# A change to a kernel

A Trainium2 kernel in raw Bass. Each change is traced through the code before it is run; then its result is given, and at the end why.

## The inputs

From the reference program:

~~~python
D_MODEL = 1024
BATCH = 1
SEQ = 512
DEPTH = 1
CONV_WIDTH = D_MODEL
CONV_K = 3
HEAD_DIM = 64
N_Q_HEADS = 8
N_KV_HEADS = 2
GQA_GROUP = N_Q_HEADS // N_KV_HEADS
WINDOW = 128
BLOCK = WINDOW
ROPE_THETA = 10000.0
Q_WIDTH = N_Q_HEADS * HEAD_DIM
KV_WIDTH = N_KV_HEADS * HEAD_DIM
D_FF = 2816
FFN_CONV_K = 3
EPS = 1e-5
IN_SIZES = (CONV_WIDTH, CONV_WIDTH, CONV_WIDTH, Q_WIDTH, KV_WIDTH, KV_WIDTH, D_MODEL, D_MODEL)
IN_WIDTH = sum(IN_SIZES)
IN_SPLITS = tuple(int(c) for c in np.cumsum(IN_SIZES)[:-1])
N_SB_HEADS = 8
N_FOX_HEADS = 8
SB_WIDTH = N_SB_HEADS * HEAD_DIM
FOX_WIDTH = N_FOX_HEADS * HEAD_DIM
MIX_WIDTH = SB_WIDTH + FOX_WIDTH
IN_WIDTH_2 = 3 * SB_WIDTH + 3 * FOX_WIDTH + N_FOX_HEADS
BLOCK_Q = 128
N_MOD = 9
EPS_2 = 1e-6
_drawn_inputs = setup_inputs
def setup_inputs(seed=0):
    out = dict(first_inputs(seed))
    for name, value in second_inputs(seed + 1).items():
        if name != "x":
            out[name + "_2"] = value
    return out
def setup_inputs(seed=0):
    import zlib
    import numpy as np
    out = dict(_drawn_inputs(seed))
    spreads = {}
    factors = {'b_attn_out': 4.341,
     'sinks': 5.548,
     'norm_ffn_w': 3.777,
     'ffn_conv_b': 5.4,
     'b_mod_2': 3.639,
     'g_ffn1_2': 6.342,
     'g_mix_2': 4.565,
     'g_q_2': 8.0,
     'g_k_2': 8.0,
     'g_ffn2_2': 7.942}
    for name, (base, spread) in spreads.items():
        noise = np.random.default_rng([zlib.crc32(name.encode()), seed]).standard_normal(out[name].shape)
        drawn = base * np.exp(spread * noise) if base else spread * noise
        out[name] = jnp.asarray(drawn.astype(out[name].dtype))
    for name, factor in factors.items():
        out[name] = (out[name] * factor).astype(out[name].dtype)
    return out
~~~

## The kernel

This version passes the check below. Parts that the changes do not touch are left out, as marked.

~~~python
from contextlib import ExitStack
import numpy as np
import concourse.bass as bass
from concourse import mybir
from concourse.alu_op_type import AluOpType as ALU
ACT = mybir.ActivationFunctionType
F32 = mybir.dt.float32
F32R = mybir.dt.float32r
I32 = mybir.dt.int32
AX_X = mybir.AxisListType.X
P = 128
SEQ = 512
TB = SEQ // P
D_MODEL = 1024
KC = D_MODEL // P
# ... lines 16 to 20 left out
IN1 = dict(cb=0, cc=1024, cx=2048, q=3072, k=3584, v=3712, gc=3840, ga=4864)
IN2 = dict(sq=0, sk=512, sv=1024, fq=1536, fk=2048, fv=2560, ff=3072)
N_FOX = 8
# ... lines 24 to 31 stand in the diff
ROPE_THETA = 10000.0
TWO_PI = 6.283185307179586
# ... lines 34 to 50 left out
AUX = 7
# ... lines 52 to 59 left out
VEC = {}
# ... lines 61 to 63 left out
        VEC[_name] = _r
# ... lines 65 to 70 left out
U = {}
def stage_units(name, strips):
    U[name] = len(UNITS)
# ... lines 74 to 79 left out
def ffn_units(name, a, a0, b, b0, down):
    t0 = 0
    for part, tiles in enumerate(FF_PARTS):
        stage_units((name, "up", part), [s for t in range(t0, t0 + tiles) for s in ((a, a0 + t * P, 0, KC), (b, b0 + t * P, 0, KC))])
        stage_units((name, "down", part), [(down, t * P, t0, tiles) for t in range(KC)])
        t0 += tiles
ffn_units(0, "w_ffn_up", 0, "w_ffn_up", D_FF, "w_ffn_down")
ffn_units(1, "w1_gate_2", 0, "w1_up_2", 0, "w1_down_2")
stage_units("gate_f", [("w_in_2", IN2["ff"] + N_FOX - P, 0, KC)])
stage_units("proj", [("w_in_2", IN2[s] + t * P, 0, KC) for names in (("sq", "sk", "sv"), ("fq", "fk", "fv")) for t in range(4) for s in names])
# ... lines 90 to 97 stand in the diff
        Y_FILL[_f, _p] = 16 + _f * FF_TILES + sum(FF_PARTS[:_p])
def constants():
# ... lines 100 to 121 left out
def two_blocks(nc, d, out):
    ctx = ExitStack()
    with ctx:
        def sb(name, shape, dt=F32, stack=ctx):
            return stack.enter_context(nc.sbuf_tensor(name, shape, dt))
        def sem(name):
            return ctx.enter_context(nc.semaphore(name))
# ... lines 129 to 135 left out
        vec = sb("vec", [P, 3 * P])
# ... lines 137 to 139 left out
        ones = sb("ones", [P, P])
# ... lines 141 to 145 left out
        small = sb("small", [P, 40])
        sink_c = sb("sink_c", [P, N_SWA_HEADS])
        bf_c = sb("bf_c", [P, N_FOX])
        mod = sb("mod", [P, MOD_TILES])
        gains = sb("gains", [P, 6 * KC])
# ... lines 151 to 156 stand in the diff
        u_hi = sb("u_hi", [P, KC, SEQ], F32R)
        u_lo = sb("u_lo", [P, KC, SEQ], F32R)
        with ExitStack() as r1:
            heads = sb("heads", [P, 6, SEQ], F32, r1)
            fq, fk, nf = (sb(n, [P, SEQ], F32, r1) for n in ("fq", "fk", "nf"))
# ... lines 162 to 183 left out
        with ExitStack() as r3:
            mod_acc = sb("mod_acc", [P, MOD_TILES, P], F32, r3)
# ... lines 186 to 201 left out
        ps = ctx.enter_context(nc.psum_tensor("ps", [P, 8, SEQ], F32))
        att = (att_a, att_b)
        raw_in = [sem(f"raw_in{n}") for n in range(SLOTS)]
        hi_cut, lo_cut, unit_done = sem("hi_cut"), sem("lo_cut"), sem("unit_done")
        bank_read = [sem(f"bank_read{n}") for n in range(2)]
        const_in, x_landed, vec_landed, pos_landed, row_landed = (
            sem(n) for n in ("const_in", "x_landed", "vec_landed", "pos_landed", "row_landed"))
        x_turned, x_set, vec_turned, vec_set = (sem(n) for n in ("x_turned", "x_set", "vec_turned", "vec_set"))
        pool_set, const_set, tables_set = sem("pool_set"), sem("const_set"), sem("tables_set")
# ... lines 211 to 217 stand in the diff
            sem(n) for n in ("rotated", "roped", "v_turned", "v_set", "k_copied", "kv_set"))
        q_hi_set, q_lo_set, v_hi_set, v_lo_set = (sem(n) for n in ("q_hi_set", "q_lo_set", "v_hi_set", "v_lo_set"))
        w_scored, w_peak, w_exped, w_prob, w_turned, w_valued, w_out = (
            sem(n) for n in ("w_scored", "w_peak", "w_exped", "w_prob", "w_turned", "w_valued", "w_out"))
        p_hi_set, p_lo_set = sem("p_hi_set"), sem("p_lo_set")
# ... lines 223 to 229 stand in the diff
        st_q_hi, st_q_lo, st_v_hi = (sem(n) for n in ("st_q_hi", "st_q_lo", "st_v_hi"))
        at_scored, at_valued, at_out, p_cut, pt_hi = (sem(n) for n in ("at_scored", "at_valued", "at_out", "p_cut", "pt_hi"))
        sb_soft, sb_kept, sb_masked, sb_later, sb_exped = (sem(n) for n in ("sb_soft", "sb_kept", "sb_masked", "sb_later", "sb_exped"))
        head_sq, head_total, head_root, head_normed = (sem(n) for n in ("head_sq", "head_total", "head_root", "head_normed"))
        fx_peak, fx_exped, fx_prob, fx_turned = (sem(n) for n in ("fx_peak", "fx_exped", "fx_prob", "fx_turned"))
        out_turned, out_copied, out_written = sem("out_turned"), sem("out_copied"), sem("out_written")
        def vcol(name, k=0):
            return vec[:, VEC[name] + k:VEC[name] + k + 1]
        def bank(b):
            return ps[:, b, :]
        def ubank(u):
            return ps[:, 3 if u == U["w_o"] + 2 else u % 2, :]
# ... lines 242 to 244 left out
            return w.rearrange("(k p) n -> p k n", p=P)[:, k0:k0 + n_k, c:c + P]
        def tri(banks, j):
# ... lines 247 to 253 stand in the diff
        w_mod = d["w_mod_2"][0]
        out_tok = out[0].rearrange("(t p) n -> p t n", p=P)
        GAIN = {"mix": lambda c: vcol("norm_mix_w", c), "ffn0": lambda c: vcol("norm_ffn_w", c)}
        SHIFT = {"mix": None, "ffn0": None}
# ... lines 258 to 268 stand in the diff
            for tb in range(TB):
                e.dma_start(x_in[:, tb, :], x_tok[:, tb, :]).then_inc(x_landed, 16)
            for u in range(N_UNITS):
# ... lines 272 to 279 stand in the diff
                    else:
                        e.wait_ge(mod_taken, m - MOD_RING + 1)
                    e.dma_start(mod_raw[m % MOD_RING][:, :], w_mod[k * P:(k + 1) * P, s0:s0 + D_MODEL]).then_inc(mod_in[m % MOD_RING], 16)
        def scalar(e):
            own = [0]
            def after_own(ins):
                ins.then_inc(act_own, 1)
                own[0] += 1
                e.wait_ge(act_own, own[0])
# ... lines 289 to 297 left out
            def squares(which, ready):
                n0 = SQ[which] * KC
                for c in range(KC):
                    ready(c)
                    if n0 + c >= 2:
                        e.wait_ge(summed, n0 + c - 1)
                    e.activation(t_b[c % 2][:, :], x[:, c, :], ACT.Square).then_inc(squared, 1)
            def root(which):
                e.preload_act_table_set(LN_EXP)
# ... lines 307 to 315 stand in the diff
                n0 = [FILL[n] for n in ("mix", "ffn0", "ffn1", "mix2", "ffn2")].index(f) * KC
                for c in range(KC):
                    e.wait_ge(normed, n0 + c + 1)
                    e.activation(u_hi[:, c, :], t_b[c % 2][:, :], ACT.Identity,
                                 bias=SHIFT[which](c) if SHIFT[which] else 0.0).then_inc(u_hi_set, 1)
            def residual(u0, which=None):
                for c in range(KC):
                    u = u0 + c
                    cut_hi(u + 2)
                    if which:
                        e.wait_ge(bank_read[u % 2], u // 2 + 1)
                        if c >= 2:
                            e.wait_ge(summed, SQ[which] * KC + c - 1)
                        e.activation(t_b[c % 2][:, :], x[:, c, :], ACT.Square).then_inc(squared, 1)
# ... lines 330 to 336 left out
            e.dma_start(pos32.bitcast(I32), d["positions"].broadcast_to([P, SEQ])).then_inc(pos_landed, 16)
            e.dma_start(sink_c[:, :], d["sinks"].broadcast_to([P, N_SWA_HEADS])).then_inc(row_landed, 16)
            e.dma_start(bf_c[:, :], d["b_f_2"].broadcast_to([P, N_FOX])).then_inc(row_landed, 16)
            for c in range(KC):
                e.wait_ge(x_turned, c + 1)
                e.activation(x[:, c, :], bank(2 + c % 4), ACT.Copy).then_inc(x_set, 1)
            squares("mix", lambda c: e.wait_ge(x_set, c + 1))
            e.wait_ge(vec_set, 3)
# ... lines 345 to 351 stand in the diff
                table = (sin_t, cos_t)[n]
                e.activation(table, table, ACT.Sin).then_inc(tables_set, 1)
            for c in range(6):
                u = U["qkv"] + c
                cut_hi(u + 2)
                e.wait_ge(unit_done, u + 1)
# ... lines 358 to 363 left out
                e.activation(dst, ubank(u), ACT.Identity, bias=vcol("b_in", IN1["q"] // P + c)).then_inc(bank_read[u % 2], 1)
            e.wait_ge(v_turned, 1)
            e.activation(v1[:, :, :], bank(6).rearrange("p (t n) -> p t n", n=P), ACT.Copy).then_inc(v_set, 1)
            for kv in range(2):
                e.wait_ge(k_copied, 2)
                e.activation(k1[:, kv, :], bank(2 + kv), ACT.Copy).then_inc(kv_set, 1)
# ... lines 370 to 441 left out
            def ffn(f, last=None):
                for part, tiles in enumerate(FF_PARTS):
                    u0 = U[f, "up", part]
                    y0 = Y_FILL[f, part]
                    for t in range(tiles):
                        j = t % 2
                        g = sum(FF_PARTS[:part]) + t
                        u = u0 + 2 * t
                        cut_hi(u + 2)
                        e.wait_ge(unit_done, u + 1)
                        e.wait_ge(y_lo_set, y0 + t - 1)
                        if f == 0:
                            e.activation(t_a[j][:, 2:2 + SEQ], ubank(u), ACT.Copy).then_inc(bank_read[u % 2], 1)
                            e.wait_ge(hidden_pre, KC + g + 1)
                            e.activation(t_b[j][:, :], t_b[j][:, :], ACT.Silu).then_inc(hidden_act, 1)
                        else:
                            if t < 2:
                                e.wait_ge(u_lo_set, (FILL[f"ffn{f}"] + 1) * KC)
                            e.activation(t_b[j][:, :], ubank(u), ACT.Silu).then_inc(bank_read[u % 2], 1)
                        cut_hi(u + 3)
                        e.wait_ge(bank_read[(u + 1) % 2], (u + 1) // 2 + 1)
                        e.activation(y_hi[:, t, :], t_b[j][:, :], ACT.Copy).then_inc(y_hi_set, 1)
                    if part < 2:
                        residual(U[f, "down", part])
# ... lines 466 to 478 stand in the diff
            def stage_q(q_src, n0):
                for h in range(2):
                    rows = slice(HEAD_DIM * h, HEAD_DIM * (h + 1))
                    e.activation(q_hi[rows, h, :], q_src[rows, :], ACT.Copy, scale=SCALE).then_inc(st_q_hi, 1)
# ... lines 483 to 488 left out
            def take_v(i):
                u = p0 + 3 * i + 2
                e.wait_ge(unit_done, u + 1)
# ... lines 492 to 512 left out
            def fox_exp(i, n):
# ... lines 514 to 516 left out
                for b in range(TB):
                    j = TB - 1 - b
                    ins = e.activation(att[n][:, TRI_OFF[j]:TRI_OFF[j] + TRI_N[j]], tri(slot_banks(i, n), j), ACT.Exp,
                                       bias=nm[:, b:b + 1], accum_out=den[:, b:b + 1])
# ... lines 521 to 532 left out
            def roots(i, t):
# ... lines 534 to 537 left out
                for c in range(2):
                    e.activation(t_b[c][:, :], t_b[c][:, :], ACT.Exp, scale=-0.5).then_inc(head_root, 1)
# ... lines 540 to 544 left out
            def take_q(i):
                u = p0 + 3 * i
                e.wait_ge(unit_done, u + 1)
                e.activation(fq[:, :], ubank(u), ACT.Copy).then_inc(bank_read[u % 2], 1)
            def fill_head(c):
                e.activation(u_hi[:, c, :], heads[:, c, :], ACT.Copy).then_inc(u_hi_set, 1)
            u = U["gate_f"]
            cut_hi(p0 + 2)
            e.wait_ge(unit_done, u + 1)
            e.wait_ge(u_lo_set, (FILL["mix2"] + 1) * KC)
# ... lines 555 to 561 stand in the diff
            stage_k_both(ubank(p0 + 1))
            e.wait_ge(f_sum, 1)
            after_own(e.activation(fe, fa, ACT.Abs))
            after_own(e.activation(fe, fe, ACT.Exp, scale=-1.0))
# ... lines 566 to 572 stand in the diff
            for i in range(N_SB):
                u = p0 + 3 * (i + 1)
# ... lines 575 to 577 left out
                if i + 1 < N_SB:
                    e.wait_ge(unit_done, u + 1)
# ... lines 580 to 585 left out
                if i + 1 < N_SB:
                    e.wait_ge(unit_done, u + 2)
# ... lines 588 to 601 left out
            for i in range(N_SB, N_STEPS):
# ... lines 603 to 612 left out
                if last:
                    fox_cut(i, 1)
                    e.wait_ge(at_valued, 2 * i + 2)
                    e.activation(u_hi[:, i, :], bank(slot_banks(i, 0)[0]), ACT.Copy).then_inc(u_hi_set, 1)
# ... lines 617 to 629 left out
                if i + 2 == N_STEPS:
                    e.activation(u_hi[:, i, :], bank(slot_banks(i, 0)[0]), ACT.Copy).then_inc(u_hi_set, 1)
                else:
                    e.activation(heads[:, i, :], bank(slot_banks(i, 0)[0]), ACT.Copy).then_inc(at_out, 1)
                stage_v(i + 1)
                if i + 2 == N_STEPS:
# ... lines 636 to 642 stand in the diff
                if c < KC:
                    cut_hi(u0 + c + 2)
                if c:
                    dst = out_sb[:, c - 1, :]
                    e.wait_ge(out_turned, c)
                    e.activation(dst, bank(2 + (c - 1) % 4), ACT.Copy).then_inc(out_copied, 1)
        def vector(e):
            own = [0]
            def after_own(ins):
                ins.then_inc(dve_own, 1)
                own[0] += 1
                e.wait_ge(dve_own, own[0])
            cut = [0]
            def cut_lo(u):
                if u >= N_UNITS or u < cut[0]:
                    return
                assert u == cut[0]
                cut[0] += 1
                n_k = UNITS[u][3]
                e.wait_ge(hi_cut, u + 1)
                e.tensor_tensor(w_lo[u % SLOTS][:, 0:n_k, :], w_raw[u % SLOTS][:, 0:n_k, :], f32(w_hi[u % SLOTS][:, 0:n_k, :]), ALU.subtract).then_inc(lo_cut, 1)
# ... lines 664 to 669 stand in the diff
                    e.tensor_copy(ssum[:, :], t_b[0][:, :]).then_inc(summed, 1)
                else:
                    e.wait_ge(summed, n)
                    e.tensor_tensor(ssum[:, :], ssum[:, :], t_b[c % 2][:, :], ALU.add).then_inc(summed, 1)
            def norm(which, first_unit):
                f = FILL[which]
                order = [FILL[n] for n in ("mix", "ffn0", "ffn1", "mix2", "ffn2")].index(f)
                n0 = order * KC
                def low(c):
                    e.wait_ge(u_hi_set, f * KC + c + 1)
                    if SHIFT[which] is None:
                        e.tensor_tensor(u_lo[:, c, :], t_b[c % 2][:, :], f32(u_hi[:, c, :]), ALU.subtract).then_inc(u_lo_set, 1)
                    else:
                        e.scalar_tensor_tensor(out=u_lo[:, c, :], in0=t_b[c % 2][:, :], scalar=SHIFT[which](c), in1=f32(u_hi[:, c, :]),
                                               op0=ALU.add, op1=ALU.subtract).then_inc(u_lo_set, 1)
                cut_lo(first_unit + 2)
                e.wait_ge(rstd_set, SQ[which] + 1)
                e.wait_ge(summed, SQ[which] * KC + KC)
                for c in range(KC):
                    if c >= 2:
                        low(c - 2)
                        e.wait_ge(u_lo_set, f * KC + c - 1)
                    e.scalar_tensor_tensor(out=t_b[c % 2][:, :], in0=x[:, c, :], scalar=GAIN[which](c), in1=rstd[:, :],
                                           op0=ALU.mult, op1=ALU.mult).then_inc(normed, 1)
                low(KC - 2)
                low(KC - 1)
            def residual(u0, gain=None, which=None):
                for c in range(KC):
# ... lines 698 to 714 stand in the diff
                if k == 0:
                    e.tensor_scalar(acc, r, c_act[:, 0:1], None, ALU.mult).then_inc(mod_taken, 1)
                else:
                    e.wait_ge(mod_taken, m)
                    e.scalar_tensor_tensor(out=acc, in0=r, scalar=c_act[:, k:k + 1], in1=acc, op0=ALU.mult, op1=ALU.add).then_inc(mod_taken, 1)
            def conv(dst, src, w_col, last_sem, bias=None):
                if bias is None:
                    after_own(e.tensor_scalar(dst, src[:, 2:2 + SEQ], w_col(2), None, ALU.mult))
# ... lines 723 to 725 left out
                e.scalar_tensor_tensor(out=dst, in0=src[:, 0:SEQ], scalar=w_col(0), in1=dst, op0=ALU.mult, op1=ALU.add).then_inc(last_sem, 1)
            e.wait_ge(const_in, 16)
            e.wait_ge(pool_set, 3)
# ... lines 729 to 845 left out
            for t in range(KC):
# ... lines 847 to 857 left out
                e.tensor_tensor(y_lo[:, t, :], t_b[j][:, :], f32(y_hi[:, t, :]), ALU.subtract).then_inc(y_lo_set, 1)
            e.wait_ge(silu_c_set, 1)
            residual(U["mix_out"], None, "ffn0")
            def ffn(f, gain=None, last=None, final=False):
                for part, tiles in enumerate(FF_PARTS):
                    u0 = U[f, "up", part]
                    y0 = Y_FILL[f, part]
                    for t in range(tiles):
                        j = t % 2
                        g = sum(FF_PARTS[:part]) + t
                        u = u0 + 2 * t
                        cut_lo(u + 2)
                        if f == 0:
                            e.wait_ge(bank_read[u % 2], u // 2 + 1)
                            conv(t_b[j][:, :], t_a[j], lambda tap: vcol("ffn_conv_w", tap * FF_TILES + g), hidden_pre, vcol("ffn_conv_b", g))
                        cut_lo(u + 3)
                        e.wait_ge(unit_done, u + 2)
                        if f == 0:
                            e.wait_ge(hidden_act, g + 1)
                        else:
                            e.wait_ge(bank_read[u % 2], u // 2 + 1)
# ... lines 879 to 922 stand in the diff
            def stage_q(q_src, n0):
                e.wait_ge(st_q_hi, n0 + 2)
                for h in range(2):
                    rows = slice(HEAD_DIM * h, HEAD_DIM * (h + 1))
                    ins = e.scalar_tensor_tensor(out=q_lo[rows, h, :], in0=q_src[rows, :], scalar=SCALE, in1=f32(q_hi[rows, h, :]),
                                                 op0=ALU.mult, op1=ALU.subtract)
# ... lines 929 to 988 left out
            def normalise(t):
                for c, (dst, g) in enumerate(((fq, "g_q_2"), (fk, "g_k_2"))):
                    e.wait_ge(head_root, 2 * t + c + 1)
                    e.scalar_tensor_tensor(out=dst[:, :], in0=dst[:, :], scalar=vcol(g, t), in1=t_b[c][:, :],
                                           op0=ALU.mult, op1=ALU.mult).then_inc(head_normed, 1)
# ... lines 994 to 997 left out
            def fill_head(pos):
                c = HEAD_ORDER[pos]
                e.wait_ge(u_hi_set, FILL["heads"] * KC + pos + 1)
                e.tensor_tensor(u_lo[:, c, :], heads[:, c, :], f32(u_hi[:, c, :]), ALU.subtract).then_inc(u_lo_set, 1)
# ... lines 1002 to 1006 left out
            e.tensor_tensor(fa.rearrange("p (t n) -> p t n", n=N_FOX), bank(6).rearrange("p (t n) -> p t n", n=P)[:, :, P - N_FOX:P],
                            bf_c[:, :].unsqueeze(1).broadcast_to([P, TB, N_FOX]), ALU.add).then_inc(f_sum, 1)
            e.wait_ge(f_log, 1)
# ... lines 1010 to 1016 stand in the diff
            for i in range(N_SB):
# ... lines 1018 to 1038 left out
            for i in range(N_SB, N_STEPS):
# ... lines 1040 to 1059 left out
                if i + 2 == N_STEPS:
                    for pos in range(4):
                        fill_head(pos)
                    e.wait_ge(u_hi_set, FILL["heads"] * KC + 5)
                    e.tensor_tensor(u_lo[:, i, :], bank(slot_banks(i, 0)[0]), f32(u_hi[:, i, :]), ALU.subtract).then_inc(u_lo_set, 1)
# ... lines 1065 to 1069 left out
            norm("ffn2", U[2, "up", 0])
            ffn(2, lambda c: factor(2, c))
        def gpsimd(e):
            e.memset(ones[:, :], 1.0).then_inc(pool_set, 1)
            e.memset(t_a[0][:, 0:2], 0.0).then_inc(pool_set, 1)
            e.memset(t_a[1][:, 0:2], 0.0).then_inc(pool_set, 1)
            for t in (q_hi, q_lo, v_hi, v_lo):
# ... lines 1077 to 1083 stand in the diff
            for t in (k_hi, k_lo):
                e.memset(f32(t[:, 1, :]), 0.0).then_inc(pool_set, 1)
            for m in range(2 * N_SB):
                a = att[m % 2]
                e.wait_ge(sb_kept, m + 1)
                for j in range(TB):
                    blk = a[:, TRI_OFF[j]:TRI_OFF[j] + P]
                    ins = e.affine_select(out=blk, in_=blk, compare_op=ALU.is_gt, fill=0.0, base=0, pattern=[[1, P]], channel_multiplier=-1)
                    if j != 2:
# ... lines 1093 to 1099 stand in the diff
                    e.wait_ge(aux_set, 2)
                e.tensor_copy(k_hi[rows, h, :], nf[rows, :]).then_inc(aux_set, 1)
                e.wait_ge(aux_set, 2 * h + 1)
                e.tensor_tensor(k_lo[rows, h, :], nf[rows, :], f32(k_hi[rows, h, :]), ALU.subtract).then_inc(aux_set, 1)
            for t in range(N_STEPS - N_SB):
                e.wait_ge(at_scored, 2 * (N_SB + t))
                for h, rows in ((0, slice(HEAD_DIM, HEAD_DIM + N_FOX)), (1, slice(0, N_FOX))):
                    c = C_IDENT + (rows.start + 2 * t + h)
                    e.wait_ge(aux_set, 4 + 2 * t + h)
                    e.tensor_copy(q_hi[rows, h, :], consts[rows, c:c + 1].broadcast_to([N_FOX, SEQ])).then_inc(aux_set, 1)
# ... lines 1110 to 1114 left out
        def tensor(e):
            def mm(out_, lhsT, rhs, start, stop=True, skip=False):
                return e.matmul(out_, lhsT, rhs, start=start, stop=stop, skip_group_check=skip)
            def turn(out_, in_, n=P):
                return e.transpose(out_, in_, consts[0:n, C_IDENT:C_IDENT + n])
# ... lines 1120 to 1134 left out
            def keep_busy(n, b=2):
                for _ in range(n):
                    mm(ps[:, b, 0:2 * P], ones_r[:, :], mask_win[:, :], True, True)
# ... lines 1138 to 1150 left out
            def total(which):
                e.wait_ge(summed, (SQ[which] + 1) * KC)
                mm(bank(AUX), ones[:, :], ssum[:, :], True, True).then_inc(total_done, 1)
# ... lines 1154 to 1249 left out
            for c in range(KC):
                unit(U["mix_out"] + c, y_act, (y_lo_set, Y_FILL["merge"]) if c == 0 else None)
            def ffn(f):
                for part, tiles in enumerate(FF_PARTS):
                    if part == 0:
                        unit_pair(U[f, "up", 0], u_act, (u_lo_set, FILL[f"ffn{f}"] * KC))
                    for t in range(2 if part == 0 else 0, 2 * tiles):
# ... lines 1257 to 1286 stand in the diff
            fl = gate[:, 2 * NF:3 * NF]
            def project_v(i):
                e.wait_ge(proj_v, i + 1)
                for tb in range(TB):
                    ins = turn(ps[:, (p0 + 3 * i + 2) % 2, tb * P:(tb + 1) * P], v_t[:, tb * P:(tb + 1) * P])
# ... lines 1292 to 1330 left out
            def head_totals(i, t):
# ... lines 1332 to 1335 left out
                for c in range(2):
                    e.wait_ge(head_sq, 2 * t + c + 1)
                    mm(bank(slot_banks(i, 0)[1 + c]), consts[:, C_HEADS:C_HEADS + P], t_b[c][:, :], True, True).then_inc(head_total, 1)
            def open_strip(c):
# ... lines 1340 to 1343 left out
                for pos in range(KC - 1):
                    e.wait_ge(u_lo_set, FILL["heads"] * KC + pos + 1)
                    head_product(u, pos)
            def head_product(u, pos):
                k, w = HEAD_ORDER[pos], u % SLOTS
                return three(ubank(u), (w_hi[w][:, k, :], w_lo[w][:, k, :]), (u_hi[:, k, :], u_lo[:, k, :]), pos == 0, pos == KC - 1)
# ... lines 1350 to 1356 stand in the diff
            unit(p0 + 2, u_act)
            e.wait_ge(f_exp, 1)
            for tb in range(TB):
                dst = ps[:, 6, tb * N_FOX:(tb + 1) * N_FOX]
                for t in range(tb + 1):
                    ins = mm(dst, consts[:, C_TRIU:C_TRIU + P] if t == tb else ones[:, :], fl[:, t * N_FOX:(t + 1) * N_FOX], t == 0, t == tb)
# ... lines 1363 to 1369 stand in the diff
            for i in range(N_STEPS):
                u = p0 + 3 * (i + 1)
# ... lines 1372 to 1374 left out
                        e.wait_ge(bank_read[u_qk % 2], u_qk // 2 + 1)
# ... lines 1376 to 1383 stand in the diff
                elif last:
                    e.wait_ge(u_lo_set, FILL["heads"] * KC + 5)
# ... lines 1386 to 1421 left out
            u0 = U[2, "down", 2]
# ... lines 1423 to 1453 left out
~~~

## The check

Each version is built for the chip and then run in the instruction-level simulator with its race detector on. The run must end, and the outputs must be finite and agree with the reference within bounds. A version can fail by a data race, a semaphore race, a deadlock, NaN or inf, wrong values, a read of memory that it has not written, or a refusal by the build. The simulator fills memory that was never written with NaN and refuses most reads of bytes that still belong to an earlier tile. The race detector takes semaphore waits and drains, with what follows from them, as order. Queue order serves between TensorE's matmuls and transposes, except in the row-tile case below; on another engine it does not order a compute instruction's write after an earlier compute instruction's read, whatever the distance. It also counts as data races, when nothing orders them, two engines on one PSUM bank and 32-partition quadrant, reads included; two matmuls from different row tiles of one tiling mode into one bank and quadrant; and two Pool instructions in which different Q7 cores both read or both write the same 16 partitions, the cores being counted from each operand's start partition. A wait on an engine's compute instruction covers its earlier compute instructions. Most reads of SBUF or PSUM bytes last written under another tensor's name are refused, padding included.

## Change 1, to the kernel above

~~~diff
--- before.py
+++ after.py
@@ -24,8 +24,9 @@
 N_MOD = 9
 MOD_TILES = N_MOD * KC
 MOD_CHUNKS = N_MOD * KC
-MOD_RING = 3
-MOD_LAG = 3
+MOD_RING = 5
+MOD_GROUPS = ((0, 20), (20, 36), (36, 56), (56, 72))
+MOD_BANKS = [(t1 - t0) // 4 for t0, t1 in MOD_GROUPS]
 EPS1 = 1e-5
 EPS2 = 1e-6
 MASKED = -1e30
@@ -90,8 +91,13 @@
 stage_units("w_o", [("w_o_2", t * P, 0, KC) for t in range(KC)])
 ffn_units(2, "w2_gate_2", 0, "w2_up_2", 0, "w2_down_2")
 N_UNITS = len(UNITS)
+MOD_AT = {}
+for _u in range(U["mix_out"] + 2, U[0, "down", 2]):
+    _m = sum(map(len, MOD_AT.values()))
+    MOD_AT[_u] = list(range(_m, min(_m + (2 if 0 <= _u - U[0, "down", 0] < KC else 1), MOD_CHUNKS)))
+assert sum(map(len, MOD_AT.values())) == MOD_CHUNKS
 FILL = {"mix": 0, "ffn0": 1, "ffn1": 2, "mix2": 3, "heads": 4, "ffn2": 5}
-SQ = {"mix": 0, "ffn0": 1, "final": 2, "ffn1": 3, "mix2": 4, "ffn2": 5}
+SQ = {"mix": 0, "ffn0": 1, "ffn1": 2, "mix2": 3, "ffn2": 4}
 Y_FILL = {"conv": 0, "merge": 8}
 for _f in range(3):
     for _p in range(3):
@@ -151,6 +157,8 @@
         c_act = sb("c_act", [P, KC])
         ssum = sb("ssum", [P, SEQ])
         rstd = sb("rstd", [P, SEQ])
+        ssum_b = sb("ssum_b", [P, SEQ])
+        w2e = sb("w2e", [P, KC])
         t_a = [sb(f"t_a{n}", [P, SEQ + 2]) for n in range(2)]
         t_b = [sb(f"t_b{n}", [P, SEQ]) for n in range(2)]
         sb("align", [P, 112])
@@ -211,7 +219,8 @@
         angle_set, silu_c_set = sem("angle_set"), sem("silu_c_set")
         act_own, dve_own, pe_own = sem("act_own"), sem("dve_own"), sem("pe_own")
         squared, summed, total_done, rstd_set = (sem(n) for n in ("squared", "summed", "total_done", "rstd_set"))
-        normed, u_hi_set, u_lo_set, x_updated = (sem(n) for n in ("normed", "u_hi_set", "u_lo_set", "x_updated"))
+        normed, u_hi_set, u_lo_set = (sem(n) for n in ("normed", "u_hi_set", "u_lo_set"))
+        summed_b, plain_total, plain_root, x_final = (sem(n) for n in ("summed_b", "plain_total", "plain_root", "x_final"))
         hidden_set, y_hi_set, y_lo_set, hidden_act = (sem(n) for n in ("hidden_set", "y_hi_set", "y_lo_set", "hidden_act"))
         hidden_pre = sem("hidden_pre")
         rotated, roped, v_turned, v_set, k_copied, kv_set = (
@@ -223,7 +232,7 @@
         o_hi_set, o_lo_set, gated, g_set, ga_set, at_set = (
             sem(n) for n in ("o_hi_set", "o_lo_set", "gated", "g_set", "ga_set", "at_set"))
         mod_in = [sem(f"mod_in{n}") for n in range(MOD_RING)]
-        mod_taken, mod_turned, mod_set = sem("mod_taken"), sem("mod_turned"), sem("mod_set")
+        mod_taken, mod_turned, mod_summed, mod_set = (sem(n) for n in ("mod_taken", "mod_turned", "mod_summed", "mod_set"))
         f_set, f_turned, f_sum, f_log, f_exp, fc_summed, fc_set, fc_turned, nf_set, aux_set = (
             sem(n) for n in ("f_set", "f_turned", "f_sum", "f_log", "f_exp", "fc_summed", "fc_set", "fc_turned", "nf_set", "aux_set"))
         proj_v, pv_turned = sem("proj_v"), sem("pv_turned")
@@ -247,7 +256,8 @@
             return ps[:, banks[TRI_BANK[j]], TRI_COL[j]:TRI_COL[j] + TRI_N[j]]
         def packed(banks):
             return [(banks[b], at, n) for b, at, n in PACKED]
-        EPS_COL = {EPS1: small[:, 0:1], EPS2: small[:, 1:2]}
+        EPS_COL = {EPS1: small[:, 0:1], EPS2: small[:, 1:2], EPS1 * EPS2: small[:, 2:3]}
+        plain_r = t_a[0][:, 2:2 + SEQ]
         v_t = t_a[0][:, 2:2 + SEQ]
         pos32 = t_a[0][:, 2:2 + SEQ]
         ang, rnd, cos_t, sin_t = att_a[:, 0:SEQ], att_a[:, SEQ:2 * SEQ], att_b[:, 0:SEQ], att_b[:, SEQ:2 * SEQ]
@@ -258,11 +268,9 @@
         for _s, _name in enumerate(("ffn1", "mix2", "ffn2")):
             GAIN[_name] = lambda c, s=_s: gains[:, s * KC + c:s * KC + c + 1]
             SHIFT[_name] = lambda c, s=_s: mod[:, 3 * s * KC + c:3 * s * KC + c + 1]
-        EPS_OF = {"mix": EPS1, "ffn0": EPS1, "final": EPS1, "ffn1": EPS2, "mix2": EPS2, "ffn2": EPS2}
+        EPS_OF = {"mix": EPS1, "ffn0": EPS1, "ffn1": EPS1 * EPS2, "mix2": EPS2, "ffn2": EPS2}
         def factor(s, c):
             return gains[:, (3 + s) * KC + c:(3 + s) * KC + c + 1]
-        MOD_CUTS = (0, 36, 48, 60, MOD_TILES)
-        MOD_BANK = (6, 5, 4, 4)
         def sync(e):
             e.dma_start(consts[:, :], d["consts"]).then_inc(const_in, 16)
             x_tok = d["x"][0].rearrange("(t p) n -> p t n", p=P)
@@ -272,8 +280,7 @@
                 if u >= SLOTS:
                     e.wait_ge(unit_done, u - SLOTS + 1)
                 e.dma_start(w_raw[u % SLOTS][:, 0:UNITS[u][3], :], strip(u)).then_inc(raw_in[u % SLOTS], 16)
-                m = u - U["mix_out"] - MOD_LAG
-                if 0 <= m < MOD_CHUNKS:
+                for m in MOD_AT.get(u - 1, ()):
                     k, s0 = m % KC, (m // KC) * D_MODEL
                     if m < MOD_RING:
                         e.wait_ge(hidden_set, KC)
@@ -307,9 +314,11 @@
                 e.wait_ge(total_done, SQ[which] + 1)
                 after_own(e.activation(rstd[:, :], bank(AUX), ACT.Ln, bias=EPS_COL[EPS_OF[which]], scale=1.0 / D_MODEL))
                 e.activation(rstd[:, :], rstd[:, :], ACT.Exp, scale=-0.5).then_inc(rstd_set, 1)
-            def norm(which, first_unit):
+            def norm(which, first_unit, groups=0):
                 cut_hi(first_unit + 2)
                 root(which)
+                if groups:
+                    e.wait_ge(mod_set, groups)
                 if first_unit:
                     e.wait_ge(unit_done, first_unit)
                 f = FILL[which]
@@ -345,7 +354,7 @@
             e.activation(c_act[:, :], vec[:, VEC["c_2"]:VEC["c_2"] + KC], ACT.Silu).then_inc(silu_c_set, 1)
             cut_hi(0)
             cut_hi(1)
-            e.wait_ge(pool_set, 3 + 4 + 2)
+            e.wait_ge(pool_set, 3 + 4 + 3)
             norm("mix", 0)
             for n in range(2):
                 e.wait_ge(angle_set, n + 1)
@@ -466,13 +475,13 @@
                 if last:
                     residual(U[f, "down", 2], last)
             norm("ffn0", U[0, "up", 0])
-            ffn(0, "final")
-            root("final")
-            squares("ffn1", lambda c: e.wait_ge(x_updated, c + 1))
-            e.wait_ge(mod_set, 1)
-            norm("ffn1", U[1, "up", 0])
+            ffn(0, "ffn1")
+            norm("ffn1", U[1, "up", 0], 1)
+            e.wait_ge(plain_total, 1)
+            after_own(e.activation(plain_r, bank(6), ACT.Ln, bias=EPS_COL[EPS1], scale=1.0 / D_MODEL))
+            e.activation(plain_r, plain_r, ACT.Exp, scale=-0.5).then_inc(plain_root, 1)
             ffn(1, "mix2")
-            norm("mix2", U["gate_f"])
+            norm("mix2", U["gate_f"], 3)
             p0 = U["proj"]
             NF = TB * N_FOX
             fa, fe, fl = (gate[:, n * NF:(n + 1) * NF] for n in range(3))
@@ -555,7 +564,7 @@
             e.activation(t_b[0][:, :], ubank(u), ACT.Copy).then_inc(bank_read[u % 2], 1)
             e.preload_act_table_set(LN_EXP)
             e.wait_ge(unit_done, p0 + 1)
-            e.wait_ge(pool_set, 9 + 2)
+            e.wait_ge(pool_set, 10 + 2)
             stage_q(ubank(p0), 0)
             cut_hi(p0 + 3)
             e.wait_ge(unit_done, p0 + 2)
@@ -566,7 +575,7 @@
             e.activation(fe, fe, ACT.Ln, bias=1.0).then_inc(f_log, 1)
             cut_hi(p0 + 4)
             take_v(0)
-            e.wait_ge(pool_set, 9 + 4)
+            e.wait_ge(pool_set, 10 + 4)
             stage_v(0)
             e.wait_ge(fc_turned, 1)
             e.activation(nf[:, :], bank(5), ACT.Copy, scale=-1.0).then_inc(nf_set, 1)
@@ -636,7 +645,7 @@
                     for c in HEAD_ORDER[5:7]:
                         fill_head(c)
             residual(U["w_o"], "ffn2")
-            norm("ffn2", U[2, "up", 0])
+            norm("ffn2", U[2, "up", 0], 4)
             ffn(2)
             u0 = U[2, "down", 2]
             for c in range(KC + 1):
@@ -664,6 +673,13 @@
             def add_square(which, c):
                 n = SQ[which] * KC + c
                 e.wait_ge(squared, n + 1)
+                if which == "ffn1":
+                    if c == 0:
+                        e.tensor_scalar(ssum_b[:, :], t_b[0][:, :], w2e[:, 0:1], None, ALU.mult).then_inc(summed_b, 1)
+                    else:
+                        e.wait_ge(summed_b, c)
+                        e.scalar_tensor_tensor(out=ssum_b[:, :], in0=t_b[c % 2][:, :], scalar=w2e[:, c:c + 1], in1=ssum_b[:, :],
+                                               op0=ALU.mult, op1=ALU.add).then_inc(summed_b, 1)
                 if c == 0:
                     if SQ[which]:
                         e.wait_ge(total_done, SQ[which])
@@ -698,17 +714,59 @@
                     u = u0 + c
                     cut_lo(u + 2)
                     e.wait_ge(unit_done, u + 1)
+                    if u0 == U[1, "down", 0] and c == 0:
+                        e.wait_ge(x_final, KC)
                     if gain is None:
                         ins = e.tensor_tensor(x[:, c, :], x[:, c, :], ubank(u), ALU.add)
                     else:
                         ins = e.scalar_tensor_tensor(out=x[:, c, :], in0=ubank(u), scalar=gain(c), in1=x[:, c, :], op0=ALU.mult, op1=ALU.add)
                     ins.then_inc(bank_read[u % 2], 1)
+                    if which == "ffn1" and c >= 4:
+                        mod_sum(0, c - 4)
+                        if c == KC - 1:
+                            mod_sum(0, 4)
                     if which:
                         add_square(which, c)
-                    mod_chunk(u - 2 - U["mix_out"])
+                    for m in MOD_AT.get(u, ()):
+                        mod_chunk(m)
+                    if u0 == U[1, "down", 0] and c < MOD_BANKS[2]:
+                        mod_sum(2, c)
+                if u0 == U[1, "down", 0]:
+                    mod_finish(2)
+            def mod_sum(g, k):
+                t = MOD_GROUPS[g][0] + 4 * k
+                e.wait_ge(mod_turned, sum(MOD_BANKS[:g]) + k + 1)
+                e.tensor_reduce(mod[:, t:t + 4], bank(2 + k).rearrange("p (t n) -> p t n", n=P), AX_X, ALU.add).then_inc(mod_summed, 1)
+            def mod_finish(g):
+                t0, t1 = MOD_GROUPS[g]
+                e.wait_ge(mod_summed, sum(MOD_BANKS[:g + 1]))
+                after_own(e.tensor_tensor(mod[:, t0:t1], mod[:, t0:t1], vec[:, VEC["b_mod_2"] + t0:VEC["b_mod_2"] + t1], ALU.add))
+                def mod_gain(s):
+                    gain = gains[:, s * KC:(s + 1) * KC]
+                    g_col = VEC[("g_ffn1_2", "g_mix_2", "g_ffn2_2")[s]]
+                    sc = mod[:, (3 * s + 1) * KC:(3 * s + 2) * KC]
+                    ins = e.scalar_tensor_tensor(out=gain, in0=sc, scalar=1.0, in1=vec[:, g_col:g_col + KC], op0=ALU.add, op1=ALU.mult)
+                    if s == 0:
+                        after_own(ins)
+                        w_col = VEC["norm_final_w"]
+                        ins = e.tensor_tensor(gain, gain, vec[:, w_col:w_col + KC], ALU.mult)
+                    return ins
+                def mod_factor(s):
+                    ga = mod[:, (3 * s + 2) * KC:(3 * s + 3) * KC]
+                    return e.tensor_scalar(gains[:, (3 + s) * KC:(4 + s) * KC], ga, 1.0, 0.5 if s != 1 else 1.0, ALU.add, ALU.mult)
+                if g == 0:
+                    ins = mod_gain(0)
+                elif g == 1:
+                    ins = mod_factor(0)
+                elif g == 2:
+                    mod_gain(1)
+                    ins = mod_factor(1)
+                else:
+                    mod_gain(2)
+                    ins = mod_factor(2)
+                ins.then_inc(mod_set, 1)
+                e.wait_ge(mod_set, g + 1)
             def mod_chunk(m):
-                if not 0 <= m < MOD_CHUNKS:
-                    return
                 s, k = m // KC, m % KC
                 acc, r = mod_acc[:, s * KC:(s + 1) * KC, :].rearrange("p t n -> p (t n)"), mod_raw[m % MOD_RING][:, :]
                 e.wait_ge(mod_in[m % MOD_RING], 16 * (m // MOD_RING + 1))
@@ -879,44 +937,32 @@
                         e.tensor_tensor(t_b[j][:, :], t_b[j][:, :], ubank(u + 1), ALU.mult).then_inc(bank_read[(u + 1) % 2], 1)
                         e.wait_ge(y_hi_set, y0 + t + 1)
                         e.tensor_tensor(y_lo[:, t, :], t_b[j][:, :], f32(y_hi[:, t, :]), ALU.subtract).then_inc(y_lo_set, 1)
-                        if f == 0:
-                            mod_chunk(u - 2 - U["mix_out"])
-                            mod_chunk(u - 1 - U["mix_out"])
+                        for v in (u, u + 1):
+                            for m in MOD_AT.get(v, ()):
+                                mod_chunk(m)
+                        if f == 1 and part == 0:
+                            if t == 0:
+                                e.wait_ge(plain_root, 1)
+                            e.scalar_tensor_tensor(out=x[:, t, :], in0=x[:, t, :], scalar=vcol("norm_final_w", t), in1=plain_r,
+                                                   op0=ALU.mult, op1=ALU.mult).then_inc(x_final, 1)
+                        if f == 1 and part == 1 and t <= MOD_BANKS[3]:
+                            if t < MOD_BANKS[3]:
+                                mod_sum(3, t)
+                            else:
+                                mod_finish(3)
                     residual(U[f, "down", part], gain, last if part == 2 else None)
             norm("ffn0", U[0, "up", 0])
-            ffn(0, None, "final")
-            def mod_columns(n, s):
-                t0, t1 = MOD_CUTS[n], MOD_CUTS[n + 1]
-                b = MOD_BANK[n]
-                return t0, t1, b
-            def mod_gains(t0, t1, b, s, turned):
-                e.wait_ge(mod_turned, turned)
-                after_own(e.tensor_tensor(mod[:, t0:t1], ps[:, b, t0:t1], vec[:, VEC["b_mod_2"] + t0:VEC["b_mod_2"] + t1], ALU.add))
-                g = VEC[("g_ffn1_2", "g_mix_2", "g_ffn2_2")[s]]
-                sc = mod[:, (3 * s + 1) * KC:(3 * s + 2) * KC]
-                e.scalar_tensor_tensor(out=gains[:, s * KC:(s + 1) * KC], in0=sc, scalar=1.0, in1=vec[:, g:g + KC], op0=ALU.add, op1=ALU.mult)
-                ga = mod[:, (3 * s + 2) * KC:(3 * s + 3) * KC]
-                ins = e.tensor_scalar(gains[:, (3 + s) * KC:(4 + s) * KC], ga, 1.0, 0.5 if s != 1 else 1.0, ALU.add, ALU.mult)
-                return ins
-            e.wait_ge(rstd_set, SQ["final"] + 1)
-            e.wait_ge(summed, SQ["final"] * KC + KC)
-            for c in range(KC + 1):
-                if c < KC:
-                    e.scalar_tensor_tensor(out=x[:, c, :], in0=x[:, c, :], scalar=vcol("norm_final_w", c), in1=rstd[:, :],
-                                           op0=ALU.mult, op1=ALU.mult).then_inc(x_updated, 1)
-                if c:
-                    add_square("ffn1", c - 1)
-            mod_gains(0, 36, 6, 0, 1).then_inc(mod_set, 1)
-            e.wait_ge(mod_set, 1)
+            w_col = VEC["norm_final_w"]
+            after_own(e.tensor_tensor(w2e[:, :], vec[:, w_col:w_col + KC], vec[:, w_col:w_col + KC], ALU.mult))
+            after_own(e.tensor_scalar(w2e[:, :], w2e[:, :], EPS2, None, ALU.add))
+            ffn(0, None, "ffn1")
+            mod_finish(0)
             norm("ffn1", U[1, "up", 0])
-            mod_gains(36, 48, 5, 1, 2).then_inc(mod_set, 1)
-            e.wait_ge(mod_set, 2)
+            for k in range(MOD_BANKS[1]):
+                mod_sum(1, k)
+            mod_finish(1)
             ffn(1, lambda c: factor(0, c), "mix2")
             norm("mix2", U["gate_f"])
-            e.wait_ge(mod_turned, 4)
-            ins = mod_gains(48, MOD_TILES, 4, 2, 4)
-            ins.then_inc(mod_set, 2)
-            e.wait_ge(mod_set, 4)
             p0 = U["proj"]
             NF = TB * N_FOX
             fa, fe, fl = (gate[:, n * NF:(n + 1) * NF] for n in range(3))
@@ -1010,7 +1056,7 @@
             e.scalar_tensor_tensor(out=fl, in0=fa, scalar=0.0, in1=fe, op0=ALU.min, op1=ALU.subtract).then_inc(f_exp, 1)
             cut_lo(p0 + 4)
             e.wait_ge(fc_summed, 1)
-            e.wait_ge(pool_set, 9 + 5)
+            e.wait_ge(pool_set, 10 + 5)
             for at in (0, HEAD_DIM):
                 e.tensor_copy(f_wide[:, :, at:at + N_FOX], ps[:, 6, 0:NF].rearrange("p (t n) -> p t n", n=N_FOX)).then_inc(fc_set, 1)
             stage_v(0)
@@ -1077,7 +1123,8 @@
                 e.memset(f32(t[:]), 0.0).then_inc(pool_set, 1)
             e.memset(small[:, 0:1], EPS1).then_inc(pool_set, 1)
             e.memset(small[:, 1:2], EPS2).then_inc(pool_set, 1)
-            e.wait_ge(mod_turned, 4)
+            e.memset(small[:, 2:3], EPS1 * EPS2).then_inc(pool_set, 1)
+            e.wait_ge(mod_turned, sum(MOD_BANKS))
             for t in (q_hi, q_lo, v_hi, v_lo):
                 e.memset(f32(t[:]), 0.0).then_inc(pool_set, 1)
             e.memset(f_wide[:, :, :], 0.0).then_inc(pool_set, 1)
@@ -1093,7 +1140,7 @@
                         ins.then_inc(sb_masked, 1)
             e.wait_ge(nf_set, 1)
             e.wait_ge(at_scored, 2 * N_SB)
-            e.wait_ge(pool_set, 9 + 7)
+            e.wait_ge(pool_set, 10 + 7)
             e.wait_ge(sb_masked, 6 * N_SB)
             for h, rows in ((0, slice(HEAD_DIM, HEAD_DIM + N_FOX)), (1, slice(0, N_FOX))):
                 if h:
@@ -1257,30 +1304,39 @@
                         unit(U[f, "up", part] + t, u_act)
                     if f == 2 and part == 2:
                         break
+                    if f == 1 and part == 0:
+                        mod_turn(2)
                     for c in range(KC):
+                        if f == 0 and part == 2 and c == 4:
+                            mod_turn(0)
                         unit(U[f, "down", part] + c, y_act, (y_lo_set, Y_FILL[f, part]) if c == 0 else None)
-            def mod_columns(n):
-                t0, t1 = MOD_CUTS[n], MOD_CUTS[n + 1]
+                    if f == 1 and part == 0:
+                        mod_turn(3)
+            def mod_turn(g):
+                t0, t1 = MOD_GROUPS[g]
+                e.wait_ge(mod_taken, -(-t1 // KC) * KC)
+                if g:
+                    e.wait_ge(mod_summed, sum(MOD_BANKS[:g]))
                 for t in range(t0, t1):
-                    ins = mm(ps[:, MOD_BANK[n], t:t + 1], mod_acc[:, t, :], ones[:, 0:1], True, True)
-                ins.then_inc(mod_turned, 1)
+                    k = (t - t0) // 4
+                    ins = turn(ps[:, 2 + k, ((t - t0) % 4) * P:((t - t0) % 4 + 1) * P], mod_acc[:, t, :])
+                    if (t - t0) % 4 == 3:
+                        ins.then_inc(mod_turned, 1)
             keep_busy(16)
             total("ffn0")
             keep_busy(28)
             ffn(0)
-            keep_busy(16)
-            total("final")
-            e.wait_ge(mod_taken, MOD_CHUNKS)
-            mod_columns(0)
-            e.wait_ge(rstd_set, SQ["final"] + 1)
-            total("ffn1")
-            mod_columns(1)
+            keep_busy(20)
+            e.wait_ge(summed_b, KC)
+            mm(bank(AUX), ones[:, :], ssum_b[:, :], True, True).then_inc(total_done, 1)
+            e.wait_ge(summed, (SQ["ffn1"] + 1) * KC)
+            mm(bank(6), ones[:, :], ssum[:, :], True, True).then_inc(plain_total, 1)
+            mod_turn(1)
+            keep_busy(4)
             ffn(1)
-            e.wait_ge(mod_set, 2)
-            mod_columns(2)
             keep_busy(16)
             total("mix2")
-            mod_columns(3)
+            keep_busy(28)
             p0 = U["proj"]
             u = U["gate_f"]
             NF = TB * N_FOX
@@ -1350,7 +1406,6 @@
             unit_pair(u, u_act, (u_lo_set, FILL["mix2"] * KC))
             unit(p0 + 1, u_act)
             e.wait_ge(bank_read[u % 2], u // 2 + 1)
-            e.wait_ge(mod_set, 1)
             for tb in range(TB):
                 ins = turn(ps[:, 6, tb * P:(tb + 1) * P], t_b[0][:, tb * P:(tb + 1) * P])
             ins.then_inc(f_turned, 1)
@@ -1363,7 +1418,6 @@
             ins.then_inc(fc_summed, 1)
             project_v(0)
             e.wait_ge(fc_set, 2)
-            e.wait_ge(mod_set, 2)
             for tb in range(TB):
                 ins = turn(ps[:, 5, tb * P:(tb + 1) * P], f_wide[:, tb, :])
             ins.then_inc(fc_turned, 1)
@@ -1376,8 +1430,6 @@
                 else:
                     e.wait_ge(st_q_lo, 3 * (i - N_SB + 1))
                     e.wait_ge(aux_set, 4 + 2 * (i - N_SB + 1))
-                if i == 0:
-                    e.wait_ge(mod_set, 4)
                 (sb_scores if i < N_SB else fox_scores)(i, 0)
                 if i == 0:
                     e.wait_ge(nf_set, 1)
~~~

### Trace

1. Hunks in order.
- Constants: `MOD_RING` 3→5; `MOD_GROUPS` cut at 0/20/36/56/72, so `MOD_BANKS`=[5,4,5,4].
- `MOD_AT` maps units to chunks; `SQ` loses "final".
- New SBUF `ssum_b` (2048 B) and `w2e` (32 B); new semaphores `summed_b`, `plain_total`, `plain_root`, `x_final`, `mod_summed`.
- `EPS_COL` gains `small[:, 2:3]`; `plain_r` views `t_a[0]`.
- sync: chunk DMAs come from `MOD_AT.get(u - 1)`.
- scalar: `norm` takes a `mod_set` count; the "final" root goes; a plain root reads bank 6; `pool_set` bases go 9→10.
- vector: weighted sum in `add_square`; `mod_sum`, `mod_finish`; the final norm of x moves into `ffn(1)`.
- gpsimd: one more memset; `mod_turned` wait is now 18.
- tensor: `mod_turn` transposes into banks 2..6; two totals; new `keep_busy` calls; three `mod_set` waits removed.

2. Does `MOD_AT` reach 72? Parts sum to 2816/128=22 tiles. `assert n` on the build needs 6 units of mix_out, then the ups and downs of parts 0 and 1, down 0 at two chunks each, and up 2. If part 0 has 8 tiles, that is 6+16+16+8+28=74 places, capped at 72. `FF_PARTS` itself is left out. `x_final` reaching `KC` needs the same 8 tiles.

3. Can sync and vector lock over the ring of 5? The DMA of chunk m waits `mod_taken` at m-4, that is, chunk m-5 consumed. It is issued in iteration v+1 for unit v, ahead of the raw strip v+2. Vector at `cut_lo(v+2)` has consumed everything through unit v-1. In the doubled stretch unit v holds m and m+1; m+1 needs chunk m-4, which belongs to v-2. In the up loop, `cut_lo(u + 3)` needs iteration u+2, whose chunk m' needs m'-5, while m'-2 is already consumed. No cycle. Where `mod_raw` lies with five slots is left out.

4. Is the merged norm right? With S the sum of x² and r the plain root, the second norm times the first equals 1/sqrt(Σx²(w²+EPS2)/D + EPS1·EPS2). `w2e` is w²+EPS2, the bias is `EPS1 * EPS2`, and gain 0 is multiplied by `norm_final_w`. The algebra holds. `small` column 2 is memset before `pool_set` 10, which scalar waits for at `3 + 4 + 3`; other uses of that column are left out.

5. Counts. `total_done` for ffn1 becomes 3 through the matmul on `ssum_b`, matching `SQ["ffn1"] + 1`. For mix2, vector waits `total_done` 3 before rewriting `ssum`, yet the plain matmul on `ssum` comes after that increment. Is this a race? Vector waited `plain_root` 1 in `ffn(1)`, which scalar raises after `plain_total`; that closes it. The `pool_set` values shift consistently: 10, then 4 memsets, `f_wide` makes 14+1, k_hi/k_lo 17.

6. Group 0. Before unit c=4 of down 2, PE waits `mod_taken` 24 (20 rounded up to a multiple of 8) and transposes tiles 0..19 into banks 2..6, raising `mod_turned` 1..5. Vector at c=4 runs `mod_sum(0, 0)` on bank 2, at c=5 bank 3, and at c=7 banks 5 and 6. A reduce over n=128 of a `[P,4,128]` view gives `[P,4]`, legal from one PSUM input to SBUF.

7. After `ffn(0)` PE runs `keep_busy(20)`, whose body is `mm(ps[:, b, 0:2 * P], ...)` with `b=2`. Can it strike the bank 2 read of step 6? PE's unit c=7 reuses the bank of c=5, so it follows the `bank_read` that vector raises at c=5, which is later in vector's stream than `mod_sum(0, 0)`. A wait on an engine's compute instruction covers its earlier compute instructions. The wait inside `unit` is in left-out lines, but the bank reuse requires it. Closed on that footing.

8. Plain total into bank 6: vector's `mod_sum(0, 4)` read bank 6 before `add_square(…, 7)`, and PE waits `summed_b` 8. Ordered. Bank 7's previous reader is the ffn0 root, long before.

9. Group 1. PE then runs `mod_turn(1)`: it waits `mod_taken` 40 and `mod_summed` 5, and writes tiles 20..23 to bank 2, 24..27 to bank 3, 28..31 to bank 4, 32..35 to bank 5. `mod_turned` becomes 6 at tile 23 and 9 at tile 35. The very next line is `keep_busy(4)`, with the default `b=2`: four matmuls over `ps[:, 2, 0:256]`, all partitions, with start set. Those columns are tiles 20 and 21 just transposed. Has vector read them by then?

10. Vector's reader is `mod_sum(1, k)` after `norm("ffn1", ...)`. For k=0 it waits `mod_turned` at 5+0+1=6 and reduces `bank(2)`. That increment belongs to the transpose of tile 23, which precedes the `keep_busy(4)` matmuls on PE; it says nothing about them. In the other direction PE has no wait between `mod_turn(1)` and `keep_busy(4)`: `keep_busy` is a bare loop of `mm`.

11. Could something indirect order the two? Vector's earlier waits in `norm` are `rstd_set` 3, `summed`, `hi_cut`, `u_hi_set` and its own `u_lo_set`. `rstd_set` derives from `total_done`, raised before `mod_turn(1)`. The cuts cannot depend on a ffn1 unit, since those wait on `u_lo_set` that this same `norm` produces. The first PE work after `keep_busy(4)` is `ffn(1)`, whose `unit_done` vector waits for only after `mod_sum(1, ...)`. So no path orders the matmul writes before the read, and none orders the read before the writes.

12. Consequence: a TensorE write and a VectorE read in bank 2, all quadrants, same columns, unordered on every schedule. The Trainium skill's PSUM page says that bank must be guarded by semaphore, since hardware does not arbitrate. If the writes come first, which is likely while vector is still normalising, the reduce also gets sums of the mask product in place of modulation columns 20 and 21, which feed `factor(0, c)`. Wrong values would follow too.

13. Remaining places. `mod_turn(2)` writes banks 2..6 after `mod_summed` 9, with no `keep_busy` before vector's sums in down 0. `mod_turn(3)` waits `mod_summed` 14, and group 3 is consumed in part 1 of `ffn(1)`, before `keep_busy(16)`. Bank 6's scalar read for `plain_root` precedes scalar's later `bank_read` work that PE depends on. In `x_final`, x is rewritten after `norm`'s reads, which `normed`, `u_hi_set` and `u_lo_set` have passed. Gains: group 1 ends at tile 35 and covers the gate 16..23 and shift 24..31; group 2 covers 32..47 as used; group 3 covers 56..71. These hold.

14. Ranking. The space and overlay of the wider ring cannot be formed from the printed lines and stays a small doubt. The unordered pair on bank 2, `keep_busy(4)` against `mod_sum(1, 0)`, is certain on every schedule and reached during the run before outputs are compared. The wrong values are its later effect. The forecast is a data race on PSUM bank 2.

Verdict before the run: it fails with a data race (chance of passing: 4 in 100).

### Result

The version failed with a data race.

~~~text
PsumBankConflict: PSUM bank conflict (core 0): DVE READ(ps) and the earlier PE WRITE(ps) both use PSUM bank 2, partitions 0-31, and nothing orders them: the earlier instruction is PE instruction #3682 and engine DVE is only synchronized with PE instructions through #3666.
Prior Instruction I-9698 :  PE Matmult out=[dt.float32@ps_set+1024:[[4096, 128], [1, 256]]] in=[dt.float32r@mask_win_set:[[256, 128], [1, 256]], dt.float32r@ones_r_set:[[128, 128], [1, 128]]] start_tensor_calc=True stop_tensor_calc=True tile_size=(128, 128) tile_position=(0, 0) 
Current Instruction I-4143 : DVE TensorReduce wait:S[mod_turned]>=6 out=[dt.float32@mod_set+20:[[72, 128], [1, 4]]] in=[dt.float32@ps_set+1024:[[4096, 128], [128, 4], [1, 128]]] op=AluOpType.add axis=AxisListType.X  update:S[mod_summed]++1
~~~

## Trying a fix

Steps 9 to 12 of the trace found this. PE #3666 is tile 23's transpose, which raises `mod_turned` to 6; 12 further transposes and the four matmuls of `keep_busy(4)` reach #3682, unordered against `mod_sum(1, 0)` on bank 2. The repair must send those matmuls to a bank with no pending reader; bank 0 is one.

~~~diff
--- before.py
+++ after.py
@@ -1333,5 +1333,5 @@
             mm(bank(6), ones[:, :], ssum[:, :], True, True).then_inc(plain_total, 1)
             mod_turn(1)
-            keep_busy(4)
+            keep_busy(4, 0)
             ffn(1)
             keep_busy(16)
~~~

Banks 2 to 5 keep the transposes for vector. Bank 0's last reader is the residual of down 2, whose reads precede the `summed_b` count of `KC` that PE awaits; the next unit there follows in PE's queue and starts its own group. Banks 6 and 7 would meet scalar's root reads. No count or space changes. The risk is a hidden second fault, above all the left-out placement of the five ring slots. Chance of passing: 85 in 100.

The patched version failed with a data race.

~~~text
RaceCondition: Single-core race (core 0)
WRITE(y_lo) without proper synchronization with prior op WRITE(f_wide) which is Pool instruction #19, but this WRITE is only synchronized with Pool instructions through #14.
Prior Instruction I-5508 :  PL Memset out=[dt.float32@f_wide_set:[[512, 128], [1, 512]]] mode=Const constant=0  update:S[pool_set]++1
Current Instruction I-4302 : DVE TensorTensor wait:S[y_hi_set]>=48 out=[dt.float32r@y_lo_set+512:[[4096, 128], [1, 512]]] in=[dt.float32@t_b1_set:[[512, 128], [1, 512]], dt.float32@y_hi_set+512:[[4096, 128], [1, 512]]] op=AluOpType.subtract  update:S[y_lo_set]++1
~~~

### A second try, on top of the first

The PSUM fault is gone: the run passes `mod_sum(1, 0)` and shows a second fault it hid. `f_wide` is Pool's fifteenth printed memset; with #14 as the tenth, which `pool_set` 10 covers, it is #19. It shares bytes with `y_lo`. The vector write waits `y_hi_set` 48, that is part 1, t=1 of `ffn(1)`. The change made Pool's gate `e.wait_ge(mod_turned, sum(MOD_BANKS))`, 18, which `mod_turn(3)` reaches after down 0 of `ffn(1)`. The old count 4 came from `mod_columns(3)`, after `total("mix2")`, and so also guarded the reused bytes. Pool must again start behind all of `ffn(1)`. The total of mix2 raises `total_done` to `SQ["mix2"] + 1`, 4; it follows every `ffn(1)` unit and every `mod_turn` in PE's stream. One gate serves all the memsets behind it.

~~~diff
--- before.py
+++ after.py
@@ -1125,5 +1125,5 @@
             e.memset(small[:, 1:2], EPS2).then_inc(pool_set, 1)
             e.memset(small[:, 2:3], EPS1 * EPS2).then_inc(pool_set, 1)
-            e.wait_ge(mod_turned, sum(MOD_BANKS))
+            e.wait_ge(total_done, SQ["mix2"] + 1)
             for t in (q_hi, q_lo, v_hi, v_lo):
                 e.memset(f32(t[:]), 0.0).then_inc(pool_set, 1)
~~~

Pool now starts its later memsets where the old kernel let it, after the last reads and writes of `y_lo` and `mod_acc`. `total("mix2")` needs none of those memsets, so no cycle arises, and `total_done` rises to 5 only later in PE's own stream. Banks 5 and 6, whose `mod_set` waits went, are covered by `mod_summed` and later waits. What remains is a third fault after `ffn(1)`, or wrong values, since neither run compared outputs. Chance of passing: 85 in 100.

The patched version passed the check.

The pass bears out both patches: no race on bank 2, none between `f_wide` and `y_lo`, and outputs within bounds; the patched version was not run on a chip. The new gate also delays the memsets of `q_hi`, `q_lo`, `v_hi` and `v_lo`, which no message names, so their overlap with `ffn(1)` is given up. "Pool must again start behind all of `ffn(1)`" is shown for `f_wide` only. Which tensors share bytes stands in left-out lines: the message shows it for `f_wide` and `y_lo`, and nothing printed shows that the memsets write over `mod_acc`. "The repair must send those matmuls to a bank with no pending reader" is too strict: leaving them out, or a wait on `mod_summed` before them, would also remove the pair on bank 2.

## Why change 1 failed

Two rules decide the case. The first stands in the check and in the Trainium skill's PSUM page: two engines on one bank and quadrant need an order between them. An increment does not cover what its engine issues after it. Before the change, `mod_columns` wrote banks 4 to 6, so filler in bank 2 met no modulation data.

The second is the check's rule on data races: tensors that share bytes need an order between one's writes and the other's accesses. A wait on a count protects the bytes only while the increment that completes the count comes after the other accesses, unless something else orders them. Change 1 moved that increment into `ffn(1)`.

A chip would be harmed (not run): overlapping accesses to the bank raise `PSUM_COLLISION`, and filler finishing first would spoil modulation columns 20 and 21. A memset landing inside `ffn(1)` could put zeros over values of `y_lo` that PE has still to read.

The trace in hindsight. The forecast was right for the first fault, for the right cause: steps 9 to 11 decided it. The second fault was missed. Step 1 notes that the `mod_turned` wait is now 18 and step 5 recounts `pool_set`, but no step asks when 18 is reached. Step 13, "Remaining places", passes over the Pool memsets behind that wait, which could now start during `ffn(1)`.

Step 1, "three `mod_set` waits removed": tensor loses four, for values 2, 1, 2 and 4. Step 13, group 1 "covers the gate 16..23": group 1 is tiles 20 to 35, and 16 to 19 are in group 0. Step 13, "group 2 covers 32..47": group 2 is 36 to 55, and 32 to 35 are in group 1. Cumulatively every column is still set before use.

Steps 2, 3, 4 and 7 leaned in part on left-out lines: part sizes, ring placement, the `small` column, `unit`'s waits. The pass of the patched version settles the doubts about them as far as the check reaches.

To carry over. When a change gives a PSUM bank real data, check every filler matmul that defaults to that bank: an increment on the producing transpose does not cover filler issued after it and before the reader. When a change moves the increments of a semaphore, ask of every wait on it which reused bytes its old place also guarded.
